# A change to a kernel

A Trainium2 kernel in raw Bass. Each change is traced through the code before it is run; then its result is given, and at the end why.

## The inputs

From the reference program:

~~~python
D_MODEL = 2048
BATCH = 1
SEQ = 512
DEPTH = 2
CHUNK = 64
N_MEM = 256
N_EVEN = (DEPTH + 1) // 2
N_ODD = DEPTH // 2
EPS = 1e-6
A_HEADS = 8
A_HEAD_DIM = 128
A_WIDTH = A_HEADS * A_HEAD_DIM
A_CONV = 4
B_HEADS = 8
B_QK_DIM = 64
B_QK_WIDTH = B_HEADS * 2 * B_QK_DIM
B_V_DIM = 2 * B_QK_DIM
B_WIDTH = B_HEADS * B_V_DIM
Q_BLOCK = 128
ROPE_THETA = 10000.0
C_WIDTH = D_MODEL
C_CONV = 3
M_HEADS = 4
M_HEAD_DIM = 128
M_WIDTH = M_HEADS * M_HEAD_DIM
AB_SIZES = (3 * A_WIDTH, A_WIDTH, A_HEADS, A_HEADS, B_QK_WIDTH, B_QK_WIDTH, B_WIDTH, B_WIDTH)
AB_IN = 4 * A_WIDTH + 2 * A_HEADS + 2 * B_QK_WIDTH + 2 * B_WIDTH
AB_OUT = A_WIDTH + B_WIDTH
kernel_name = 'hybrid_gdn_diffattn_shortconv_trunk'
_drawn_inputs = setup_inputs
def setup_inputs(seed: int = 0) -> dict:
    key = jax.random.key(seed)
    ks = jax.random.split(key, 22)
    f32 = jnp.float32
    def normal(k, shape, scale):
        return jax.random.normal(k, shape, f32) * scale
    def gain(k, shape):
        return 1.0 + normal(k, shape, 0.05)
    dt = jnp.exp(jax.random.uniform(ks[10], (N_EVEN, A_HEADS), f32, math.log(1e-3), math.log(1e-1)))
    return {
        'x': normal(ks[0], (BATCH, SEQ, D_MODEL), 1.0),
        'mem': normal(ks[1], (BATCH, N_MEM, D_MODEL), 1.0),
        'norm_pre': gain(ks[2], (DEPTH, D_MODEL)),
        'norm_post': gain(ks[3], (DEPTH, D_MODEL)),
        'xattn_norm_pre': gain(ks[4], (DEPTH, D_MODEL)),
        'xattn_norm_post': gain(ks[5], (DEPTH, D_MODEL)),
        'mem_norm': gain(ks[6], (DEPTH, D_MODEL)),
        'ab_w_in': normal(ks[7], (N_EVEN, D_MODEL, AB_IN), D_MODEL ** -0.5),
        'a_conv': normal(ks[8], (N_EVEN, A_CONV, 3 * A_WIDTH), A_CONV ** -0.5),
        'a_A_log': jnp.log(jax.random.uniform(ks[9], (N_EVEN, A_HEADS), f32, 1.0, 16.0)),
        'a_dt_bias': jnp.log(jnp.expm1(dt)),
        'a_out_norm': gain(ks[11], (N_EVEN, A_HEAD_DIM)),
        'b_lambda': normal(ks[12], (N_EVEN, 4, B_QK_DIM), 0.1),
        'b_out_norm': gain(ks[13], (N_EVEN, B_V_DIM)),
        'ab_w_out': normal(ks[14], (N_EVEN, AB_OUT, D_MODEL), AB_OUT ** -0.5),
        'c_w_in': normal(ks[15], (N_ODD, D_MODEL, 4 * C_WIDTH), D_MODEL ** -0.5),
        'c_conv': normal(ks[16], (N_ODD, C_CONV, C_WIDTH), C_CONV ** -0.5),
        'c_w_out': normal(ks[17], (N_ODD, C_WIDTH, D_MODEL), C_WIDTH ** -0.5),
        'm_w_q': normal(ks[18], (DEPTH, D_MODEL, 2 * M_WIDTH), D_MODEL ** -0.5),
        'm_w_kv': normal(ks[19], (DEPTH, D_MODEL, 2 * M_WIDTH), D_MODEL ** -0.5),
        'm_w_o': normal(ks[20], (DEPTH, M_WIDTH, D_MODEL), M_WIDTH ** -0.5),
    }
def setup_inputs(seed=0):
    import zlib
    import numpy as np
    out = dict(_drawn_inputs(seed))
    spreads = {}
    factors = {}
    for name, (base, spread) in spreads.items():
        noise = np.random.default_rng([zlib.crc32(name.encode()), seed]).standard_normal(out[name].shape)
        drawn = base * np.exp(spread * noise) if base else spread * noise
        out[name] = jnp.asarray(drawn.astype(out[name].dtype))
    for name, factor in factors.items():
        out[name] = (out[name] * factor).astype(out[name].dtype)
    return out
~~~

## The kernel

This version passes the check below. Parts that the changes do not touch are left out, as marked.

~~~python
import concourse.bass as bass
import concourse.mybir as mybir
import math
from contextlib import ExitStack
import numpy as np
F32, F32R = mybir.dt.float32, mybir.dt.float32r
ALU, ACT, AX = mybir.AluOpType, mybir.ActivationFunctionType, mybir.AxisListType
P = 128
T, D, MEM = 512, 2048, 256
KT = D // P
TT = T // P
EPS = 1e-6
HEADS, HD = 8, 128
QK = 64
MH = 4
CH = 64
LAM_INIT = 0.8 - 0.6 * math.exp(0.0)
AB_B = 4 * 1024 + 2 * HEADS
RAW_SLOTS, SPLIT_SLOTS = 4, 4
CW = 4 * 256
NEG = -1e30
BASE = 16
LEVELS = (16, 32)
AB_ITERS = 8
C_AB, P_AB = 0, 0
C_KV, P_KV = C_AB + 16 * AB_ITERS, P_AB + 4 * AB_ITERS
C_OUT0, P_OUT0 = C_KV + 32, P_KV + 8
C_Q0, P_Q0 = C_OUT0 + 32, P_OUT0 + 8
C_O0, P_O0 = C_Q0 + 16, P_Q0 + 4
C_C, P_C = C_O0 + 8, P_O0 + 8
C_OUT1, P_OUT1 = C_C + 128, P_C + 32
C_Q1, P_Q1 = C_OUT1 + 32, P_OUT1 + 8
C_O1, P_O1 = C_Q1 + 16, P_Q1 + 4
# ... lines 34 to 42 left out
PARAM = {}
# ... lines 44 to 55 left out
    def did(self, name=None):
        self.n += 1
        if name is not None:
            self.book[name] = self.n
        self.book["/"] = max(self.book.get("/", 0), self.n)
        return self.sem, 1
    def __call__(self, name, i=0):
        return self.sem, i * self.book.get("/", 0) + self.book.get(name, 1)
    def last(self):
        return self.sem, self.i * self.book.get("/", 0) + self.n
# ... lines 66 to 72 left out
def weighted(names, first, last, weights):
    at_, total = [0.0], sum(weights.get(n, weights.get(n[0], 1.0)) for n in names[:-1])
# ... lines 75 to 77 left out
def placed(names, first, places):
    at_ = [first]
    for n in names[:-1]:
        at_.append(at_[-1] + places.get(n, places.get(n[0])))
    assert at_[-1] < 64, at_
    return at_
D_PLACES = {"tr": 5, "dk": 6, "qb": 2, "vb": 2, "e1": 3, "e2": 8, "e5": 2, "p": 1, "y4": 3, "y5": 2, "uw": 2,
            "r": 1, "s0": 2, "s2": 2, "s4": 2, "s6": 2, "s": 1, "s7": 4}
B_REPLY = {"vt": 1.2, "a": 0.8, "a00": 2.0, "a10": 2.0, "b": 1.2, "b03": 1.8, "b13": 1.8, "f": 0.6}
D_SLOTS, B_SLOTS = placed(D_HOPS, 1, D_PLACES), weighted(B_HOPS, 18, 63, B_REPLY)
C_PLACES = {"s0": 5, "t": 0, "s": 2, "o": 2, "t3": 2}
C_SLOTS = placed(C_HOPS, 42, C_PLACES)
LAST_UNITS = ([(f, t) for f in (0, 1) for t in range(TT)] + [(f, t) for f in (2, 3) for t in (0, 1)]
# ... lines 91 to 100 stand in the diff
    return HEADS + 2 * (it - 4) + n if like >= 4 else 2 * it + n
START_SPLITS = {(0, 0): 0, (0, 1): 1, (1, 1): 2, (1, 3): 3, (2, 1): 4, (2, 3): 5, (3, 1): 6, (3, 3): 7}
def start_chunk(c):
    return (c % 2, 4 * (c // 2)) if c < 8 else (c // 4, 4 * (c % 4))
def opening_chunk(c):
# ... lines 106 to 108 left out
def hops_at(names, slots, lo, hi):
    return [n for n, s in zip(names, slots) if lo <= s < hi]
def build(nc, books, dram):
    ctx = ExitStack()
    with ctx:
        sb = lambda name, width, dt=F32: ctx.enter_context(nc.sbuf_tensor(name, [P, width], dt))
        sem = lambda name: ctx.enter_context(nc.semaphore(name))
        steps = lambda name: Steps(sem(name), books.setdefault(name, {}))
        X = sb("residual", KT * T)
        H_hi, H_lo = sb("input_hi", KT * T, F32R), sb("input_lo", KT * T, F32R)
        raw = sb("weights_raw", RAW_SLOTS * CW)
        w_hi, w_lo = sb("weights_hi", SPLIT_SLOTS * CW, F32R), sb("weights_lo", SPLIT_SLOTS * CW, F32R)
# ... lines 121 to 127 left out
        acc = [ctx.enter_context(nc.psum_tensor(f"acc{n}", [P, T], F32)) for n in range(4)]
        m01 = ctx.enter_context(nc.psum_tensor("m01", [P, 2, T], F32))
        m23 = ctx.enter_context(nc.psum_tensor("m23", [P, 2, T], F32))
        M = [m01[:, 0, :], m01[:, 1, :], m23[:, 0, :], m23[:, 1, :]]
        c_ = lambda name: const[:, CONST[name][0]:CONST[name][1]]
        p_ = lambda name: par[:, PARAM[name][0]:PARAM[name][1]]
        pcol = lambda name, k: par[:, bass.ds(PARAM[name][0] + k, 1)]
# ... lines 135 to 141 left out
        stat, powed, minus_half = cols(8), cols(8), cols(8)
# ... lines 143 to 176 left out
        v_feat = wk(2 * MEM)
        mem_sum, mem_part = v_feat[:, 0:MEM], v_feat[:, MEM:2 * MEM]
        kv_at = work_w - 4 * MH * MEM
        assert wk.end <= kv_at
        mk, mv = wk(2 * MH * MEM, kv_at), wk(2 * MH * MEM)
# ... lines 182 to 188 stand in the diff
        token_y = lambda f, t: Y[:, t * D + f * T:t * D + (f + 1) * T]
        token_x = lambda f, t: X.rearrange("p (k n) -> p k n", n=T)[:, 4 * f:4 * f + 4, t * P:(t + 1) * P]
        square_sums = beta[:, 0:4 * TT]
        uu, cu, cv, bb = cq[:, 0:2 * T], cq[:, 2 * T:4 * T], cz[:, 0:2 * T], cz[:, 2 * T:4 * T]
        bank = lambda pair, n, width=T: acc[2 * (pair % 2) + n][:, 0:width]
        head2 = lambda t: t.rearrange("p (h n) -> p h n", h=2)
# ... lines 195 to 203 left out
        xt = lambda k: X[:, bass.ds(k * T, T)]
        yt = lambda k: Y[:, bass.ds(k * T, T)]
# ... lines 206 to 213 left out
        hi_ready, lo_ready, chunk_used = sem("hi_ready"), sem("lo_ready"), sem("chunk_used")
        acc_free = sem("acc_free")
        blocks_out, blocks_in, inverse_out, inverse_in = (sem(n) for n in ("blocks_out", "blocks_in", "inverse_out", "inverse_in"))
        const_set = sem("const_set")
        SM, SA, SV, SG = steps("start_mm"), steps("start_act"), steps("start_vec"), steps("start_pool")
        EA, EV = steps("evac_act"), steps("evac_vec")
        GM, GA, GV, GG = steps("delta_mm"), steps("delta_act"), steps("delta_vec"), steps("delta_pool")
        BM, BA, BV, BG = steps("attn_mm"), steps("attn_act"), steps("attn_vec"), steps("attn_pool")
        MM, MA, MV, MG = steps("mem_mm"), steps("mem_act"), steps("mem_vec"), steps("mem_pool")
        OA, OG = steps("outproj_act"), steps("outproj_pool")
        ZA, ZV = steps("split_act"), steps("split_vec")
        NM, NA, NV, NG = steps("norm_mm"), steps("norm_act"), steps("norm_vec"), steps("norm_pool")
# ... lines 226 to 232 left out
        def _(sp):
# ... lines 234 to 312 left out
            def cross_loads(l):
                for c in range(16):
                    j, kt0 = opening_chunk(c)
# ... lines 316 to 339 left out
        def _(act):
            is_split = set()
            def split(g, n=0):
                if isinstance(n, int):
                    g, n = g + 16 * n, 0
                    if g >= CHUNKS or g in is_split:
                        return
                    is_split.add(g)
                c, s = g % RAW_SLOTS, g % SPLIT_SLOTS
                act.wait_ge(raw_in[c], 16 * (g // RAW_SLOTS + 1) + 16 * (16 // RAW_SLOTS) * n)
                if g >= SPLIT_SLOTS:
                    act.wait_ge(chunk_used, 16 * n + g - SPLIT_SLOTS + 1)
                act.activation(w_hi[:, s * CW:(s + 1) * CW], raw[:, c * CW:(c + 1) * CW], ACT.Copy)\
                    .then_inc(hi_ready, 1)
# ... lines 354 to 440 left out
            def attn(name, i):
# ... lines 442 to 455 left out
                elif name[0] == "a":
# ... lines 457 to 461 left out
                    if t < TT:
                        n = (t + 1) * P
                        act.wait_ge(*BV(f"nm{h}{t}", i))
                        for m in range(2):
                            act.activation(prob[:, m * T:m * T + n], M[m][:, 0:n], ACT.Exp, bias=nmx[:, m:m + 1],
                                           scale=QK ** -0.5, accum_out=ssum[:, m:m + 1])\
# ... lines 468 to 482 left out
            def tanh_conv(it, sec, n):
# ... lines 484 to 486 left out
                act.activation(tanh_t[:, n * T:(n + 1) * T], (qc, kc, vc)[sec][:, n * T:(n + 1) * T], ACT.Tanh,
                               scale=0.5).then_inc(*EA.did(f"t{sec}{n}"))
# ... lines 489 to 567 left out
            def take_values(q):
                l, j, pair = q // 4, q % 4, P_KV + q
                act.wait_ge(chunk_used, done_at(pair))
                act.wait_ge(acc_free, 2 * pair)
                act.wait_ge(*MG("pow"))
                for m in range(2):
                    v0 = (l * 2 + m) * MH * HD + 256 * (j - 2)
                    act.activation(mv[:, v0:v0 + 256], bank(pair, m, 256), ACT.Copy, scale=t2[:, m:m + 1])\
                        .then_inc(acc_free, 1)
            for c in range(32):
# ... lines 578 to 583 left out
                    attn("begin_k" if c else "begin", 3)
                for name in hops_at(B_HOPS, B_SLOTS, 2 * c, 2 * c + 2):
                    attn(name, 3)
                if c >= 24:
                    split_input(0, xt, C_OUT0, c - 24, c - 23)
# ... lines 589 to 621 stand in the diff
                    for h in (2 * n, 2 * n + 1):
                        act.wait_ge(acc_free, 2 * (P_Q[l] + 2 + n) + h % 2 + 1)
                        act.activation(zt(h), cz[:, h * T:(h + 1) * T], ACT.Tanh, scale=0.5).then_inc(*CA.did(f"zt{h}"))
                def outputs(n):
                    act.wait_ge(chunk_used, LAYERS_Q[l] + 13)
                    for h in (2 * n, 2 * n + 1):
                        act.wait_ge(*CV(f"y{h}", l))
                        act.activation(H_hi[:, h * T:(h + 1) * T], cq[:, h * T:(h + 1) * T], ACT.Copy)\
                            .then_inc(*CA.did(f"hi{h}"))
# ... lines 631 to 678 left out
            split_input(1, yt, C_OUT1, 12)
            out_phase(2, C_OUT1, P_OUT1, 4)
            norm(2)
            cross(1)
            def last_projection():
                for u, (f, t) in enumerate(LAST_UNITS):
                    if u in (0, 4, 8):
                        for c in (u // 2 + 2, u // 2 + 3):
                            split(C_O1 + c)
                    act.wait_ge(*FM(f"u{u}"))
# ... lines 689 to 695 stand in the diff
                        act.activation(xt(k), M[k % 4], ACT.Copy).then_inc(*FA.did(f"x{k}"))
            last_projection()
        @block.tensor
        def _(pe):
            def rows(out, col, n):
                for t in range(n):
                    last = pe.matmul(out(t), col(t).broadcast_to([P, P]), ident, start=True, stop=True)
                return last
            def chunk(g, pair, kt0, last_kt, width=T, hi=None, lo=None, ready=None, between=None, n=0):
                if isinstance(n, int):
                    g, pair, n = g + 16 * n, pair + 4 * n, 0
                s = g % SPLIT_SLOTS
                hi = hi or (lambda k: H_hi[:, k * T:(k + 1) * T])
                lo = lo or (lambda k: H_lo[:, k * T:(k + 1) * T])
                pe.wait_ge(lo_ready, 16 * n + g + 1)
                if kt0 == 0 and pair >= 2:
                    pe.wait_ge(acc_free, 2 * (pair - 1) + 8 * n)
                for k in range(4):
                    kt = kt0 + k
                    if ready is not None:
                        pe.wait_ge(*ready(kt))
                    for j in range(2):
                        o = s * CW + k * 256 + j * P
                        out = acc[2 * (pair % 2) + j][:, 0:width]
                        pe.matmul(out, w_hi[:, o:o + P], hi(kt), start=kt == 0, stop=False)
                        pe.matmul(out, w_hi[:, o:o + P], lo(kt), start=False, stop=False)
                        last = pe.matmul(out, w_lo[:, o:o + P], hi(kt), start=False, stop=kt == last_kt)
                    if k == 3:
                        last.then_inc(chunk_used, 1)
                    if between is not None:
                        between(k)
# ... lines 727 to 756 left out
            def delta(name, i):
# ... lines 758 to 807 left out
                elif name[0] == "r":
# ... lines 809 to 814 left out
                    for h in range(2):
                        at_ = (h * TT * 2 + c) * P
# ... lines 817 to 877 left out
            def ab_round(it, like):
                hop, i = (delta, it - 1) if like <= 4 else (attn, it - 5)
                names, slots = (D_HOPS, D_SLOTS) if like <= 4 else (B_HOPS, B_SLOTS)
                for c in range(16):
# ... lines 882 to 891 left out
                    j, kt0 = start_chunk(c) if like == 0 else (c // 4, 4 * (c % 4))
                    chunk(C_AB + 16 * like + c, P_AB + 4 * like + j, kt0, KT - 1, between=between,
                          ready=(lambda kt: SV(f"lo{kt}")) if like == 0 and c < 8 and c % 2 == 0 else None, n=it - like)
# ... lines 895 to 899 left out
            def value_chunk(g, pair, kt0, l, between):
# ... lines 901 to 904 left out
                for k in range(4):
                    kt = kt0 + k
# ... lines 907 to 916 left out
            def mem_rms(c, k):
                if (c, k) == (2, 2):
# ... lines 919 to 922 left out
                    last.then_inc(*MM.did("ss"))
                elif (c, k) == (3, 2):
                    pe.wait_ge(*MG("pow"))
                    rows(lambda m: acc[3][:, m * P:(m + 1) * P], lambda m: t2[:, m:m + 1], 2).then_inc(*MM.did("rows"))
            for c in range(32):
# ... lines 928 to 934 left out
                    pe.wait_ge(*MV("rms"))
                if c % 16 >= 8:
                    value_chunk(C_KV + c, P_KV + c // 4, 4 * (c % 4), l, between)
                    continue
# ... lines 939 to 969 stand in the diff
                        s = (g + n) % SPLIT_SLOTS
                        if half == 0:
                            pe.wait_ge(lo_ready, g + n + 1)
                            pe.wait_ge(acc_free, 2 * (pair + n - 1))
                        for kt in (2 * half, 2 * half + 1):
                            pe.wait_ge(*ready(kt))
                            x = slice(kt * T, (kt + 1) * T)
                            for j in range(2):
                                o = s * CW + kt * 256 + j * P
                                pe.matmul(bank(pair + n, j), w_hi[:, o:o + P], H_hi[:, x], start=kt == 0, stop=False)
                                pe.matmul(bank(pair + n, j), w_hi[:, o:o + P], H_lo[:, x], start=False, stop=False)
                                last = pe.matmul(bank(pair + n, j), w_lo[:, o:o + P], H_hi[:, x], start=False, stop=kt == 3)
                        if half == 1:
                            last.then_inc(chunk_used, 1)
            def out_phase(r, c0, p0, per, ready):
# ... lines 985 to 1007 stand in the diff
                        x = slice(kt * T, (kt + 1) * T)
                        at_ = lambda n, j: ((c0 + 2 * q + n) % SPLIT_SLOTS) * CW + k * 256 + j * P
                        pe.wait_ge(*high(kt))
                        if kt == KT - 1:
# ... lines 1012 to 1032 stand in the diff
                if (c, k) == (9, 2):
                    pe.wait_ge(*NV("sum", r))
                    for t in range(TT):
                        last = pe.matmul(M[0][:, t:t + 1], acc_sq[:, t * P:(t + 1) * P], ones, start=True, stop=True)
                    last.then_inc(*NM.did("ss2"))
                if (c, k) == (10, 0):
                    pe.wait_ge(*NG("pow2", r))
                    rows(lambda t: M[1][:, t * P:(t + 1) * P], lambda t: powed[:, t:t + 1], TT)\
                        .then_inc(*NM.did("rows2"))
            def cross(l, r):
                CM.round(l)
                def hop(name):
                    h = int(name[1])
                    if name[0] == "s":
                        pe.wait_ge(acc_free, 2 * (P_Q[l] + h // 2) + h % 2 + 1)
                        if h == 0:
                            pe.wait_ge(*NV("rs", r))
# ... lines 1050 to 1067 left out
                for c in range(8, 16):
# ... lines 1069 to 1072 left out
                    j, kt0 = opening_chunk(c)
# ... lines 1074 to 1076 left out
            def last_projection():
                def part(u, first, end):
                    f, t = LAST_UNITS[u]
                    s = (C_O1 + 2 * f) % SPLIT_SLOTS
                    at_ = slice(t * P, (t + 1) * P)
# ... lines 1082 to 1089 left out
                    for kt in range(first, end):
                        if u < 3:
                            pe.wait_ge(*CV(f"lo{kt}", 1))
                        hi, lo = (H[:, kt * T:(kt + 1) * T][:, at_] for H in (H_hi, H_lo))
# ... lines 1094 to 1098 left out
                def turned(k):
# ... lines 1100 to 1103 left out
                    for t in range(TT):
                        last = pe.transpose(M[k % 4][:, t * P:(t + 1) * P], xt(k)[:, t * P:(t + 1) * P], ident)
                        if t == 0 and k in (6, 14):
                            last.then_inc(chunk_used, 2)
                    last.then_inc(*FM.did(f"x{k}"))
                for u in range(3):
                    part(u, 0, 2)
                for u in range(len(LAST_UNITS)):
                    part(u, 2 if u < 3 else 0, 4)
# ... lines 1113 to 1121 stand in the diff
                for c in range(8 if first else 0, 16):
                    chunk(C_C + c, P_C + c // 4, 4 * (c % 4), KT - 1, n=n,
                          between=(lambda k: next_rms(1, c, k)) if first else None)
            conv_group(0, first=True)
# ... lines 1126 to 1132 stand in the diff
        def _(dve):
            TTO, STT, TS = dve.tensor_tensor, dve.scalar_tensor_tensor, dve.tensor_scalar
            is_split = set()
            def split(g, n=0):
                if isinstance(n, int):
                    g, n = g + 16 * n, 0
                    if g >= CHUNKS or g in is_split:
                        return
                    is_split.add(g)
                c, s = g % RAW_SLOTS, g % SPLIT_SLOTS
                dve.wait_ge(hi_ready, 16 * n + g + 1)
                TTO(w_lo[:, s * CW:(s + 1) * CW], raw[:, c * CW:(c + 1) * CW],
                    w_hi[:, s * CW:(s + 1) * CW].bitcast(F32), ALU.subtract).then_inc(lo_ready, 1)
            dve.wait_ge(params_in, 16)
            def start_low(k):
                dve.wait_ge(*SA(f"hi{k}"))
# ... lines 1149 to 1210 left out
            def delta(name, i):
# ... lines 1212 to 1215 left out
                def halve(s):
# ... lines 1217 to 1221 left out
                    for x in range(n):
                        below = low_n[:, x, 0:16 * s].rearrange("p (j i) -> p i j", i=BASE)[:, s:2 * s, :]
                        first = low_t[:, x, 0:16 * s].rearrange("p (j c) -> p c j", c=BASE)[:, 0:s, :]
# ... lines 1225 to 1382 left out
            def keep(it, sec, n):
                pair = P_AB + 4 * it + 1 + sec
# ... lines 1385 to 1480 left out
            def take_keys(q):
                l, j, pair = q // 4, q % 4, P_KV + q
# ... lines 1483 to 1486 left out
            def split_input(r, src, c0, first=0, end=KT):
# ... lines 1488 to 1491 left out
                for k in range(first, end):
                    dve.wait_ge(*ZA(f"hi{k}", r))
                    TTO(H_lo[:, k * T:(k + 1) * T], src(k), H_hi[:, k * T:(k + 1) * T].bitcast(F32), ALU.subtract)\
                        .then_inc(*ZV.did(f"lo{k}"))
            for c in range(32):
# ... lines 1497 to 1505 left out
                if c in (4, 8, 20, 24):
                    take_keys(c // 4 - 1)
                for name in hops_at(B_HOPS, B_SLOTS, 2 * c, 2 * c + 2):
                    attn(name, 3)
                if c >= 24:
# ... lines 1511 to 1565 stand in the diff
                    if w < 8:
                        dve.wait_ge(*NV.last())
                    TTO(Y[:, 0:w * T] if w > 1 else acc_sq, Y[:, 0:w * T], Y[:, w * T:2 * w * T], ALU.add)\
                        .then_inc(*NV.did("sum"))
                if c == 9:
                    dve.wait_ge(*NM("ss2", r))
                    TS(stat[:, 0:4], M[0][:, 0:4], 1.0 / D, EPS, ALU.mult, ALU.add).then_inc(*NV.did("stat2"))
            def next_rows(r):
                dve.wait_ge(*NM("rows2", r))
                dve.tensor_copy(rs[:, :], M[1]).then_inc(*NV.did("rs"))
                dve.wait_ge(*NV.last())
            def cross(l, r):
# ... lines 1578 to 1581 left out
                def take(n):
                    dve.wait_ge(chunk_used, LAYERS_Q[l] + opening_done(n))
                    for j in range(2):
                        dst = (cq, cz)[n // 2][:, (2 * (n % 2) + j) * T:(2 * (n % 2) + j + 1) * T]
                        if n < 2:
                            dve.tensor_copy(dst, bank(P_Q[l] + n, j)).then_inc(acc_free, 1)
                        else:
                            TTO(dst, bank(P_Q[l] + n, j), rs[:, :], ALU.mult).then_inc(acc_free, 1)
# ... lines 1590 to 1643 left out
            def last_projection():
# ... lines 1645 to 1652 left out
                def added(t):
                    dve.wait_ge(*FG(f"pow{t}"))
                    dve.wait_ge(*FV(f"g3{t}"))
                    for f in range(4):
                        y4 = token_y(f, t).rearrange("p (k n) -> p k n", n=P)
                        STT(out=y4, in0=y4, scalar=powed[:, t:t + 1], in1=token_x(f, t), op0=ALU.mult, op1=ALU.add)\
                            .then_inc(*FV.did(f"z{f}{t}"))
# ... lines 1660 to 1755 left out
        def _(pool):
            def power(src, dst, n):
                return pool.tensor_tensor(dst[:, 0:n], src[:, 0:n], minus_half[:, 0:n], ALU.pow)
# ... lines 1759 to 1772 left out
                pool.tensor_tensor(powed[:, 0:8], k_den, half, ALU.pow).then_inc(*GG.did("pow"))
# ... lines 1774 to 1783 left out
            def attention_pair(i):
# ... lines 1785 to 1790 left out
                for src, dst, tag in ((qc, qr, "q"), (kc, kr, "k")):
                    pool.tensor_tensor(head2(dst), head2(src), cos, ALU.mult).then_inc(*BG.did("cos_" + tag))
                if i == 3:
                    pool.wait_ge(*MV("stat"))
                    pool.tensor_tensor(t2[:, 0:2], t1[:, 0:2], minus_half[:, 0:2], ALU.pow).then_inc(*MG.did("pow"))
                for h in range(2):
                    pool.wait_ge(*BV(f"stat{h}", i))
                    power(stat, powed, 4).then_inc(*BG.did(f"pow{h}"))
# ... lines 1799 to 1801 left out
            for r in range(3):
                OG.round(r)
                NG.round(r)
                if r == 0:
                    pool.wait_ge(reloaded, 16 * KT)
                elif r == 2:
                    pool.wait_ge(*VV("y1", 7))
# ... lines 1809 to 1826 stand in the diff
                pool.wait_ge(*FV(f"stat{t}"))
                pool.tensor_tensor(powed[:, t:t + 1], stat[:, t:t + 1], minus_half[:, 0:1], ALU.pow).then_inc(*FG.did(f"pow{t}"))
def done_at(pair):
    for p0, c0, n, per in ((P_O1, C_O1, 8, 1), (P_Q1, C_Q1, 4, 4), (P_OUT1, C_OUT1, 8, 4), (P_C, C_C, 32, 4),
                           (P_O0, C_O0, 8, 1), (P_AB, C_AB, 52, 4)):
        if not isinstance(pair, int) or pair >= p0:
            return c0 + per * (pair - p0 + 1)
# ... lines 1834 to 1869 left out
    for final in (False, True):
# ... lines 1871 to 1878 left out
~~~

## The check

Each version is built for the chip and then run in the instruction-level simulator with its race detector on. The run must end, and the outputs must be finite and agree with the reference within bounds. A version can fail by a data race, a semaphore race, a deadlock, NaN or inf, wrong values, a read of memory that it has not written, or a refusal by the build. The simulator fills memory that was never written with NaN and refuses most reads of bytes that still belong to an earlier tile.

## Change 1, to the kernel above

~~~diff
--- before.py
+++ after.py
@@ -91,10 +91,11 @@
               + [(f, t) for t in (2, 3) for f in (2, 3)])
 PROJECTED_AFTER = 0
 AHEAD = 2
-ACT_AHEAD, VECTOR_AHEAD = (1, 6, 7, 11, 12), (5, 8, 9, 13, 14)
+ACT_AHEAD, VECTOR_AHEAD = (8, 9, 11, 13), (9, 10, 12, 14)
+HALF, EARLY = T // 2, 8
 def split_ahead(split, tiles_, k, c0):
     if k in tiles_:
-        split(c0 + tiles_.index(k) + 3)
+        split(c0 + tiles_.index(k) + 4)
 def ab_done(pair):
     return C_AB + 4 * (pair - P_AB + 1)
 def z_head(it, like, n):
@@ -182,7 +183,9 @@
         mem_in_sb = work[:, kv_at:kv_at + KT * MEM]
         Y, acc_sq, cq, cz = wk(KT * T, 0), wk(T), wk(MH * T), wk(MH * T)
         assert wk.end <= kv_at
-        sqt, rs_sq = cq[:, 0:2 * T], acc_sq
+        rs_sq = acc_sq
+        sqt = lambda k: cq[:, (k % 2 if k < 12 else k - 12) * T:((k % 2 if k < 12 else k - 12) + 1) * T]
+        token_half = lambda part: slice(part * HALF, (part + 1) * HALF)
         cp, cpt = Y[:, 0:2 * T], Y[:, 2 * T:4 * T]
         zt = lambda h: Y[:, (4 + h) * T:(5 + h) * T]
         gain = lambda f: (mk, mv)[f // 2][:, f % 2 * T:(f % 2 + 1) * T]
@@ -589,33 +592,59 @@
             take_values(7)
             def out_square(r, n, pair):
                 for j in range(2):
-                    final = (n, j) == (7, 1)
-                    act.wait_ge(*((chunk_used, done_at(pair)) if final else (acc_free, 2 * pair + j + 1)))
+                    act.wait_ge(acc_free, 2 * pair + j + 1)
                     if n:
                         act.wait_ge(*OG(f"a{2 * n + j - 2}", r))
-                    act.activation(sqt[:, j * T:(j + 1) * T], bank(pair, j) if final else yt(2 * n + j), ACT.Square)\
-                        .then_inc(*OA.did(f"s{2 * n + j}"))
+                    act.activation(sqt(2 * n + j), yt(2 * n + j), ACT.Square).then_inc(*OA.did(f"s{2 * n + j}"))
+            def last_square(r, part, pair):
+                for j in range(2):
+                    if part and j:
+                        act.wait_ge(chunk_used, done_at(pair))
+                    else:
+                        act.wait_ge(*NM(f"y{14 + j}{part}", r))
+                    act.activation(sqt(14 + j)[:, token_half(part)], bank(pair, j)[:, token_half(part)], ACT.Square)\
+                        .then_inc(*OA.did(f"s{14 + j}{part}"))
             def out_phase(r, c0, p0, per):
                 OA.round(r)
                 for n in range(8):
                     for c in range(per):
-                        split(c0 + per * n + c + 1)
+                        if c0 + per * n + c + 1 < c0 + 8 * per:
+                            split(c0 + per * n + c + 1)
                         if c == 0 and n:
                             out_square(r, n - 1, p0 + n - 1)
-                for c in (1, 2):
-                    split(c0 + 8 * per + c)
-                out_square(r, 7, p0 + 7)
+                if per == 1:
+                    for c in range(3):
+                        split(c0 + 8 + c)
+                last_square(r, 0, p0 + 7)
+                if per == 1:
+                    last_square(r, 1, p0 + 7)
+                    split(c0 + 8 + 3)
+                else:
+                    for c in range(2):
+                        split(c0 + 8 * per + c)
             def norm(r):
                 NA.round(r)
                 gain = ("x_pre", "norm_pre", "x_pre")[r]
-                layer = (0, 1, 1)[r]
+                layer, c0, last = (0, 1, 1)[r], (C_Q0, C_C, C_Q1)[r], (P_OUT0 + 7, P_O0 + 7, P_OUT1 + 7)[r]
+                def high(k, tag, part):
+                    act.wait_ge(*NG(f"x{k}{tag}", r))
+                    act.activation(H_hi[:, k * T:(k + 1) * T][:, part], xt(k)[:, part], ACT.Copy,
+                                   scale=pcol(gain, layer * KT + k)).then_inc(*NA.did(f"hi{k}{tag}"))
+                for k in range(2, EARLY):
+                    high(k, "a", token_half(0))
+                    if k == 3:
+                        split(c0 + 2)
+                    if k == 6:
+                        if r != 1:
+                            last_square(r, 1, last)
+                        split(c0 + 3)
                 for k in range(KT):
-                    act.wait_ge(*(NG(f"x{k}", r) if k > 1 else NV(f"x{k}", r)))
                     if k > 1:
-                        act.activation(H_hi[:, k * T:(k + 1) * T], xt(k), ACT.Copy, scale=pcol(gain, layer * KT + k))\
-                            .then_inc(*NA.did(f"hi{k}"))
+                        high(k, "b" if k < EARLY else "", token_half(1) if k < EARLY else slice(0, T))
+                    else:
+                        act.wait_ge(*NV(f"x{k}b", r))
                     act.activation(yt(k), xt(k), ACT.Square).then_inc(*NA.did(f"sq{k}"))
-                    split_ahead(split, ACT_AHEAD, k, (C_Q0, C_C, C_Q1)[r])
+                    split_ahead(split, ACT_AHEAD, k, c0)
             def cross(l):
                 CA.round(l)
                 def gate(n):
@@ -689,7 +718,7 @@
                     if u > 1:
                         pf, pt = LAST_UNITS[u - 2]
                         act.wait_ge(*FA(f"s{pf}{pt}"))
-                    act.activation(sqt[:, (u % 2) * T:(u % 2 + 1) * T], acc[u % 4][:, :], ACT.Square,
+                    act.activation(sqt(u % 2), acc[u % 4][:, :], ACT.Square,
                                    accum_out=square_sums[:, 4 * t + f:4 * t + f + 1]).then_inc(*FA.did(f"s{f}{t}"))
                     for k in (2 * u, 2 * u + 1) if u < 8 else ():
                         act.wait_ge(*FM(f"x{k}"))
@@ -939,31 +968,53 @@
                 chunk(C_KV + c, P_KV + c // 4, 4 * (c % 4), KT - 1, width=MEM, between=between,
                       ready=(lambda kt: MV(f"lo{l}{kt}")) if c % 16 < 4 else None,
                       hi=lambda k: mem_h(H_hi, l, k), lo=lambda k: mem_h(H_lo, l, k))
-            def ss_part(part, first, final):
-                for t in range(TT):
+            def ss_part(part, first, tiles_=range(TT)):
+                for t in tiles_:
                     last = pe.matmul(M[0][:, t:t + 1], part[:, t * P:(t + 1) * P], ones, start=first and t == 0,
-                                     stop=final, skip_group_check=True)
+                                     stop=True, skip_group_check=True)
                 return last
-            def last_chunk(g, pair, kt0, last_kt, r):
-                s = g % SPLIT_SLOTS
-                pe.wait_ge(lo_ready, g + 1)
-                if kt0 == 0:
-                    pe.wait_ge(acc_free, 2 * (pair - 1))
-                for j in range(2):
-                    for k in range(4):
-                        kt = kt0 + k
-                        o = s * CW + k * 256 + j * P
-                        x = slice(kt * T, (kt + 1) * T)
-                        pe.matmul(bank(pair, j), w_hi[:, o:o + P], H_hi[:, x], start=kt == 0, stop=False)
-                        pe.matmul(bank(pair, j), w_hi[:, o:o + P], H_lo[:, x], start=False, stop=False)
-                        last = pe.matmul(bank(pair, j), w_lo[:, o:o + P], H_hi[:, x], start=False, stop=kt == last_kt)
-                    if j == 0:
-                        last.then_inc(*NM.did("last0"))
-                    else:
-                        last.then_inc(chunk_used, 1)
-                    if j == int(last_kt < KT - 1):
-                        pe.wait_ge(*OG("a13", r))
-                        ss_part(acc_sq, True, False)
+            def last_sums(r, part):
+                for k in (14, 15):
+                    pe.wait_ge(*OA(f"s{k}{part}", r))
+                    last = ss_part(sqt(k), False, (2 * part, 2 * part + 1))
+                last.then_inc(*NM.did(f"ss{part}"))
+            def norm_rows(r, part):
+                pe.wait_ge(*NG(f"pow{part}", r))
+                rows(lambda t: M[1][:, (2 * part + t) * P:(2 * part + t + 1) * P],
+                     lambda t: powed[:, 2 * part + t:2 * part + t + 1], 2).then_inc(*NM.did(f"rows{part}"))
+            def whole_sums(r):
+                pe.wait_ge(*OG("a11", r))
+                ss_part(acc_sq, True)
+                for k in (12, 13):
+                    pe.wait_ge(*OA(f"s{k}", r))
+                    ss_part(sqt(k), False)
+            def last_pair(g, pair, per, r):
+                pe.wait_ge(acc_free, 2 * (pair - 1))
+                for part in range(2):
+                    for c in range(per):
+                        s = (g + c) % SPLIT_SLOTS
+                        if part == 0:
+                            pe.wait_ge(lo_ready, g + c + 1)
+                        for j in range(2):
+                            out = bank(pair, j)[:, token_half(part)]
+                            for k in range(4):
+                                kt, o = 4 * c + k, s * CW + k * 256 + j * P
+                                hi, lo = (H[:, kt * T:(kt + 1) * T][:, token_half(part)] for H in (H_hi, H_lo))
+                                pe.matmul(out, w_hi[:, o:o + P], hi, start=part == 0 and kt == 0, stop=False,
+                                          skip_group_check=True)
+                                pe.matmul(out, w_hi[:, o:o + P], lo, start=False, stop=False, skip_group_check=True)
+                                last = pe.matmul(out, w_lo[:, o:o + P], hi, start=False, stop=kt == 4 * per - 1,
+                                                 skip_group_check=True)
+                            if part and j:
+                                last.then_inc(chunk_used, 1)
+                            elif c == per - 1:
+                                last.then_inc(*NM.did(f"y{14 + j}{part}"))
+                            if part == 0 and c == per - 1 and j == int(per == 1):
+                                whole_sums(r)
+                            if part and (c, j) == (0, 0):
+                                last_sums(r, 0)
+                            if part and (c, j) == ((1, 0) if per > 1 else (0, 1)):
+                                norm_rows(r, 0)
             def two_chunks(g, pair, ready):
                 for half in range(2):
                     for n in range(2):
@@ -985,23 +1036,40 @@
                 NM.round(r)
                 if per == 1:
                     two_chunks(c0, p0, ready)
-                for n in range(0 if per > 1 else 2, 8):
+                for n in range(0 if per > 1 else 2, 7):
                     for c in range(per):
-                        if n == 7 and c == per - 1:
-                            last_chunk(c0 + per * n + c, p0 + n, 4 * c, 4 * per - 1, r)
-                        else:
-                            chunk(c0 + per * n + c, p0 + n, 4 * c, 4 * per - 1, ready=ready if n == 0 else None)
-            def norm(r):
-                pe.wait_ge(*OA("s14", r))
-                ss_part(sqt[:, 0:T], False, False)
-                pe.wait_ge(*OA("s15", r))
-                ss_part(sqt[:, T:2 * T], False, True).then_inc(*NM.did("ss"))
-                pe.wait_ge(*NG("pow", r))
-                rows(lambda t: M[1][:, t * P:(t + 1) * P], lambda t: powed[:, t:t + 1], TT).then_inc(*NM.did("rows"))
+                        chunk(c0 + per * n + c, p0 + n, 4 * c, 4 * per - 1, ready=ready if n == 0 else None)
+                last_pair(c0 + 7 * per, p0 + 7, per, r)
             def opening(r, c0, p0):
-                high = lambda kt: NA(f"hi{kt}", r) if kt > 1 else NV(f"hi{kt}", r)
-                pe.wait_ge(acc_free, 2 * p0)
-                for q in range(4):
+                for part, tag in enumerate("ab"):
+                    for q, n in ((0, 0), (0, 1), (1, 0), (1, 1)):
+                        if part == 0:
+                            pe.wait_ge(lo_ready, c0 + 2 * q + n + 1)
+                            if q == 0:
+                                pe.wait_ge(acc_free, 2 * (p0 - 1 + n))
+                        for k in range(4):
+                            kt = 4 * q + k
+                            hi, lo = (H[:, kt * T:(kt + 1) * T][:, token_half(part)] for H in (H_hi, H_lo))
+                            at_ = [((c0 + 2 * q + n) % SPLIT_SLOTS) * CW + k * 256 + j * P for j in range(2)]
+                            out = [bank(p0 + n, j)[:, token_half(part)] for j in range(2)]
+                            if n == 0:
+                                pe.wait_ge(*(NA(f"hi{kt}{tag}", r) if kt > 1 else NV(f"hi{kt}{tag}", r)))
+                            for j in range(2):
+                                pe.matmul(out[j], w_hi[:, at_[j]:at_[j] + P], hi, start=part == 0 and kt == 0, stop=False,
+                                          skip_group_check=True)
+                                pe.matmul(out[j], w_lo[:, at_[j]:at_[j] + P], hi, start=False, stop=False,
+                                          skip_group_check=True)
+                            if n == 0:
+                                pe.wait_ge(*NV(f"lo{kt}{tag}", r))
+                            for j in range(2):
+                                last = pe.matmul(out[j], w_hi[:, at_[j]:at_[j] + P], lo, start=False, stop=False,
+                                                 skip_group_check=True)
+                        if part:
+                            last.then_inc(chunk_used, 1)
+                        elif q == 0:
+                            (last_sums, norm_rows)[n](r, 1)
+                high = lambda kt: NA(f"hi{kt}", r)
+                for q in (2, 3):
                     pe.wait_ge(lo_ready, c0 + 2 * q + 2)
                     for k in range(4):
                         kt = 4 * q + k
@@ -1012,21 +1080,26 @@
                             pe.wait_ge(*NV(f"lo{kt}", r))
                             for n, j in ((0, 0), (0, 1), (1, 0), (1, 1)):
                                 o = at_(n, j)
-                                pe.matmul(bank(p0 + n, j), w_hi[:, o:o + P], H_hi[:, x], start=False, stop=False)
-                                pe.matmul(bank(p0 + n, j), w_lo[:, o:o + P], H_hi[:, x], start=False, stop=False)
-                                last = pe.matmul(bank(p0 + n, j), w_hi[:, o:o + P], H_lo[:, x], start=False, stop=True)
+                                pe.matmul(bank(p0 + n, j), w_hi[:, o:o + P], H_hi[:, x], start=False, stop=False,
+                                          skip_group_check=True)
+                                pe.matmul(bank(p0 + n, j), w_lo[:, o:o + P], H_hi[:, x], start=False, stop=False,
+                                          skip_group_check=True)
+                                last = pe.matmul(bank(p0 + n, j), w_hi[:, o:o + P], H_lo[:, x], start=False, stop=True,
+                                                 skip_group_check=True)
                                 if j == 1:
                                     last.then_inc(chunk_used, 1)
                             continue
                         for n, j in ((0, 0), (0, 1), (1, 0), (1, 1)):
                             o = at_(n, j)
-                            pe.matmul(bank(p0 + n, j), w_hi[:, o:o + P], H_hi[:, x], start=kt == 0, stop=False)
-                            pe.matmul(bank(p0 + n, j), w_lo[:, o:o + P], H_hi[:, x], start=False, stop=False)
+                            pe.matmul(bank(p0 + n, j), w_hi[:, o:o + P], H_hi[:, x], start=False, stop=False,
+                                      skip_group_check=True)
+                            pe.matmul(bank(p0 + n, j), w_lo[:, o:o + P], H_hi[:, x], start=False, stop=False,
+                                      skip_group_check=True)
                         pe.wait_ge(*NV(f"lo{kt}", r))
                         for n, j in ((0, 0), (0, 1), (1, 0), (1, 1)):
                             o = at_(n, j)
-                            last = pe.matmul(bank(p0 + n, j), w_hi[:, o:o + P], H_lo[:, x], start=False,
-                                             stop=kt == KT - 1)
+                            last = pe.matmul(bank(p0 + n, j), w_hi[:, o:o + P], H_lo[:, x], start=False, stop=False,
+                                             skip_group_check=True)
                             if k == 3 and j == 1:
                                 last.then_inc(chunk_used, 1)
             def next_rms(r, c, k):
@@ -1113,9 +1186,7 @@
                     for k in (2 * u, 2 * u + 1) if u < 8 else ():
                         turned(k)
             out_phase(0, C_OUT0, P_OUT0, 4, lambda kt: ZV(f"lo{kt}", 0))
-            norm(0)
             cross(0, 0)
-            norm(1)
             def conv_group(n, first=False):
                 if first:
                     opening(1, C_C, P_C)
@@ -1126,7 +1197,6 @@
             with pe.Fori(1, 8) as n:
                 conv_group(n)
             out_phase(2, C_OUT1, P_OUT1, 4, lambda kt: ZV(f"lo{kt}", 1))
-            norm(2)
             cross(1, 2)
             last_projection()
         @block.vector
@@ -1511,55 +1581,82 @@
                     split_input(0, xt, C_OUT0, c - 24, c - 23)
             def out_phase(r, c0, p0, per):
                 def take(n):
-                    if n < 7:
-                        dve.wait_ge(chunk_used, done_at(p0 + n))
+                    dve.wait_ge(chunk_used, done_at(p0 + n))
                     for j in range(2):
-                        if n == 7:
-                            dve.wait_ge(*(OA("s15", r) if j else NM("last0", r)))
                         dve.tensor_copy(yt(2 * n + j), bank(p0 + n, j)).then_inc(acc_free, 1)
                 for n in range(8):
                     for c in range(per):
-                        split(c0 + per * n + c + 1)
+                        if c0 + per * n + c + 1 < c0 + 8 * per:
+                            split(c0 + per * n + c + 1)
                         if c == 0 and n:
                             take(n - 1)
-                for c in (1, 2):
-                    split(c0 + 8 * per + c)
-                take(7)
+                if per == 1:
+                    for c in range(3):
+                        split(c0 + 8 + c)
+            def take_last(r, part):
+                pair = (P_OUT0 + 7, P_O0 + 7, P_OUT1 + 7)[r]
+                for j in range(2):
+                    dve.wait_ge(*(OA(f"s15{part}", r) if j else NM(f"y14{part}", r)))
+                    dve.tensor_copy(yt(14 + j)[:, token_half(part)], bank(pair, j)[:, token_half(part)])\
+                        .then_inc(*((acc_free, 1) if part else NV.did()))
             def norm(r):
                 NV.round(r)
-                dve.wait_ge(*NM("ss", r))
-                TS(stat[:, 0:4], M[0][:, 0:4], 1.0 / D, EPS, ALU.mult, ALU.add).then_inc(*NV.did("stat"))
-                dve.wait_ge(*NM("rows", r))
                 post = ("norm_post", "x_post", "norm_post", "x_post")[r]
                 pre = ("x_pre", "norm_pre", "x_pre", None)[r]
                 layer, next_layer = r // 2, (0, 1, 1, 1)[r]
-                def scaled(k):
-                    STT(out=yt(k), in0=yt(k), scalar=pcol(post, layer * KT + k), in1=M[1], op0=ALU.mult, op1=ALU.mult)\
-                        .then_inc(*NV.did(f"y{k}"))
-                def whole(k):
-                    dve.wait_ge(*NV(f"y{k}", r))
-                    TTO(xt(k), xt(k), yt(k), ALU.add).then_inc(*NV.did(f"x{k}"))
+                c0 = (C_Q0, C_C, C_Q1)[r]
+                def stat_of(part):
+                    dve.wait_ge(*NM(f"ss{part}", r))
+                    o = slice(2 * part, 2 * part + 2)
+                    TS(stat[:, o], M[0][:, o], 1.0 / D, EPS, ALU.mult, ALU.add).then_inc(*NV.did(f"stat{part}"))
+                def scaled(k, tag, part):
+                    STT(out=yt(k)[:, part], in0=yt(k)[:, part], scalar=pcol(post, layer * KT + k), in1=M[1][:, part],
+                        op0=ALU.mult, op1=ALU.mult).then_inc(*NV.did(f"y{k}{tag}"))
+                def whole(k, tag, part):
+                    dve.wait_ge(*NV(f"y{k}{tag}", r))
+                    TTO(xt(k)[:, part], xt(k)[:, part], yt(k)[:, part], ALU.add).then_inc(*NV.did(f"x{k}{tag}"))
                     dve.wait_ge(*NV.last())
-                    TS(H_hi[:, k * T:(k + 1) * T], xt(k), pcol(pre, next_layer * KT + k), None, ALU.mult)\
-                        .then_inc(*NV.did(f"hi{k}"))
-                    low(k)
-                def low(k):
-                    dve.wait_ge(*(NA(f"hi{k}", r) if k > 1 else NV.last()))
-                    STT(out=H_lo[:, k * T:(k + 1) * T], in0=xt(k), scalar=pcol(pre, next_layer * KT + k),
-                        in1=H_hi[:, k * T:(k + 1) * T].bitcast(F32), op0=ALU.mult, op1=ALU.subtract)\
-                        .then_inc(*NV.did(f"lo{k}"))
-                dve.wait_ge(acc_free, 2 * (P_OUT0 + 8, P_O0 + 8, P_OUT1 + 8, P_O1 + 8)[r])
-                scaled(0)
-                whole(0)
-                scaled(1)
-                scaled(2)
-                whole(1)
-                for k in range(3, KT + 2):
-                    if k < KT:
-                        scaled(k)
-                    if k == 3 or k > 4:
-                        low(k - 1 if k == 3 else k - 2)
-                    split_ahead(split, VECTOR_AHEAD, k, (C_Q0, C_C, C_Q1)[r])
+                    TS(H_hi[:, k * T:(k + 1) * T][:, part], xt(k)[:, part], pcol(pre, next_layer * KT + k), None, ALU.mult)\
+                        .then_inc(*NV.did(f"hi{k}{tag}"))
+                    low(k, tag, part)
+                def low(k, tag, part):
+                    dve.wait_ge(*(NA(f"hi{k}{tag}", r) if k > 1 else NV.last()))
+                    STT(out=H_lo[:, k * T:(k + 1) * T][:, part], in0=xt(k)[:, part], scalar=pcol(pre, next_layer * KT + k),
+                        in1=H_hi[:, k * T:(k + 1) * T][:, part].bitcast(F32), op0=ALU.mult, op1=ALU.subtract)\
+                        .then_inc(*NV.did(f"lo{k}{tag}"))
+                take_last(r, 0)
+                stat_of(0)
+                if r == 1:
+                    take_last(r, 1)
+                    split(c0 + 3)
+                else:
+                    split(c0)
+                for part, end in enumerate((EARLY, KT)):
+                    tile_ = lambda k: (k, "ab"[part] if k < EARLY else "", token_half(part) if k < EARLY else slice(0, T))
+                    if part:
+                        split(c0 + 3)
+                        stat_of(1)
+                    dve.wait_ge(*NM(f"rows{part}", r))
+                    scaled(*tile_(0))
+                    whole(*tile_(0))
+                    scaled(*tile_(1))
+                    scaled(*tile_(2))
+                    whole(*tile_(1))
+                    if part == 0:
+                        split(c0 + 1)
+                    for k in range(3, end + 2):
+                        if k == EARLY and part:
+                            dve.wait_ge(acc_free, 2 * (P_OUT0 + 8, P_O0 + 8, P_OUT1 + 8)[r])
+                        if k < end:
+                            scaled(*tile_(k))
+                        if k == 3 or k > 4:
+                            low(*tile_(k - 1 if k == 3 else k - 2))
+                        if part:
+                            split_ahead(split, VECTOR_AHEAD, k, c0)
+                        elif k == 5 and r != 1:
+                            take_last(r, 1)
+                        elif k == 6:
+                            split(c0 + 2)
                 dve.wait_ge(*NA("sq15", r))
             def sum_squares(r, c):
                 for w in {7: (8,), 8: (4, 2, 1)}.get(c, ()):
@@ -1809,18 +1906,22 @@
                 else:
                     pool.wait_ge(*NM("ss2", r - 1))
                 pool.memset(acc_sq, 0.0).then_inc(*OG.did())
-                for k in range(KT - 2):
+                for k in range(KT - 4):
                     pool.wait_ge(*OA(f"s{k}", r))
                     pool.wait_ge(*OG.last())
-                    pool.tensor_tensor(acc_sq, acc_sq, sqt[:, (k % 2) * T:(k % 2 + 1) * T], ALU.add)\
-                        .then_inc(*OG.did(f"a{k}"))
-                pool.wait_ge(*NV("stat", r))
-                power(stat, powed, 4).then_inc(*NG.did("pow"))
-                for k in range(KT):
-                    if k < 2:
-                        continue
-                    pool.wait_ge(*NV(f"y{k}", r))
-                    pool.tensor_tensor(xt(k), xt(k), yt(k), ALU.add).then_inc(*NG.did(f"x{k}"))
+                    pool.tensor_tensor(acc_sq, acc_sq, sqt(k), ALU.add).then_inc(*OG.did(f"a{k}"))
+                def added(k, tag, part):
+                    pool.wait_ge(*NV(f"y{k}{tag}", r))
+                    pool.tensor_tensor(xt(k)[:, part], xt(k)[:, part], yt(k)[:, part], ALU.add)\
+                        .then_inc(*NG.did(f"x{k}{tag}"))
+                for part, tag in enumerate("ab"):
+                    o = slice(2 * part, 2 * part + 2)
+                    pool.wait_ge(*NV(f"stat{part}", r))
+                    pool.tensor_tensor(powed[:, o], stat[:, o], minus_half[:, o], ALU.pow).then_inc(*NG.did(f"pow{part}"))
+                    for k in range(2, EARLY):
+                        added(k, tag, token_half(part))
+                for k in range(EARLY, KT):
+                    added(k, "", slice(0, T))
                 pool.wait_ge(*NV("stat2", r))
                 power(stat, powed, 4).then_inc(*NG.did("pow2"))
             for t in range(TT):
~~~

### Trace

**Step 1. The diff, hunk by hunk.**
- Constants: new `ACT_AHEAD`, `VECTOR_AHEAD`, `HALF` = 256, `EARLY` = 8. `split_ahead` starts at chunk +4.
- `sqt` becomes a function: k<12 alternates two slots of `cq`, and 12..15 get slots 0..3.
- ACT: `last_square` squares the last pair by token half. `out_phase` splits fewer chunks ahead. `norm` runs tiles 2..7 by half, with `last_square(r, 1, last)` inside the loop when `r != 1`.
- PE: `last_pair`, `last_sums` and `norm_rows` write acc banks, M[0] and M[1] by halves; `whole_sums` takes all the tiles. `opening` runs its first eight tiles by halves.
- DVE: `take_last` and `stat_of` are new. `norm` is a two-part loop, with `take_last(r, 1)` at k == 5 when `r != 1`.
- Pool: sums 12 squares instead of 14, then does powers and residual adds by half.

**Step 2. `sqt` slots.** Slots 0 and 1 serve k = 0..11. k = 12 and 13 reuse slots 0 and 1 once ACT has waited `OG(f"a{2 * n + j - 2}")`, which is a10 and a11. k = 14 and 15 take slots 2 and 3, which Pool does not read in this phase. PE reads 12..15 after `OA(s..)`. Pool's loop ends at a11, which is what `whole_sums` waits for. No overlap appears here.

**Step 3. Written bits in the last pair.** Does part 1 with `start=False` find stale bits? The first matmul of each j has start=True at part 0, kt 0. The Trainium skill's page on PSUM says this clears the bits of the whole 2 KiB bank, so columns 256:512 overwrite first and then add. In M[0], `first and t == 0` clears once and the later columns overwrite. The values hold.

**Step 4. Acc banks in `opening`.** P_Q0 = 48. Pair 48 uses acc[0..1] after `acc_free` ≥ 94, when pairs up to 46 are released. Pair 49 uses acc[2..3] after ≥ 96, when pair 47 is released. Pair 47 is released only by `take_last(r, 1)`, so its place in DVE's order matters.

**Step 5. M[1] between halves.** Can PE write rows1 while DVE reads the first half? `norm_rows(r, 1)` waits `NG pow1`, which follows `NV stat1`. DVE issues stat1 after every part 0 `scaled`. The bank is ordered by that chain.

**Step 6. Round 0 up to rows0.** With per = 4, PE completes y140 and y150. ACT does s140 and s150, then PE does `last_sums(0, 0)` after part 1, c 0, j 0. DVE runs `take_last(0, 0)`, then `stat_of(0)`. Pool does pow0. PE does rows0 at (1, 0). ACT splits c0 once chunk 0 of the pair is used, and DVE splits c0 after it. Nothing here needs a later event.

**Step 7. Round 0, tiles 2..7 of half a.** The question is whether s151 is produced before its waiter blocks the producer.
- DVE issues `scaled(0)`, `whole(0)`, `scaled(1)`, `scaled(2)`, `whole(1)`, `split(c0 + 1)`.
- k = 3: `scaled(3)`, `low(2)`. k = 4: `scaled(4)`.
- k = 5: `scaled(5)`, `low(3)`, then `elif k == 5 and r != 1: take_last(r, 1)`.
- `take_last(0, 1)` copies j = 0 after y141. For j = 1 it waits `OA(f"s15{part}", r)`, that is s151. OA counts s0..s13, s140, s150, s141, s151, so the value is 18.
- Only ACT issues s151, in `last_square(r, 1, last)`. For r = 0 that call sits in `norm` under `if k == 6`, after `high(k, "a", token_half(0))` of the same trip.
- `high(6, "a")` starts with `act.wait_ge(*NG(f"x{k}{tag}", r))`, that is x6a. NG counts pow0, x2a, x3a, x4a, x5a, x6a, so the value is 6.
- Pool issues x6a in `added(6, "a", ...)` after `NV(f"y{k}{tag}", r)`, that is y6a.
- y6a comes from `scaled(6)`, which DVE issues only in trip k = 6, behind the k = 5 wait.

The circle is DVE at s151, ACT at x6a, Pool at y6a, and then DVE again.

**Step 8. Could a count let one of these waits through early?** NV in round 0 runs: two from `take_last(0, 0)`, stat0, y0a, x0a, hi0a, lo0a, y1a, y2a, x1a, hi1a, lo1a, y3a, lo2a, y4a, y5a, lo3a, y6a. So y6a is 18 and DVE has issued only 17. Every round traces the same NV order, since the part 1 `take_last` increments `acc_free` in all rounds. `__call__` returns `book[name]` plus `i` times `book["/"]`, and the book keeps one number for each name. Pool's NG order and ACT's OA order are also the same in every round, because per = 1 still gives s140, s150, s141, s151. No smaller value exists, and the circle stands on every schedule.

**Step 9. PE in the meantime.** PE takes hi and lo of tiles 0..3 and then waits in `last_sums(0, 1)` for s141, which is also behind ACT's `high(6)`. It cannot supply anything to the circle.

**Step 10. Round 1, NM order.** With per = 4 the order is y140, y150, ss0, rows0, y141. With per = 1, `c == per - 1` holds at c = 0, so y141 is issued third, then ss0, then rows0. `did` keeps one number per name, and round 2's survives when DVE is traced: ss0 = 3. In round 1 `stat_of(0)` would therefore be met by y141 and read M[0] with `last_sums(1, 0)` still unordered on the same bank. That is a data race, but it lies after round 0.

**Step 11. Operands.** The new half-width slices are dense, and each matmul output stays in one bank. Pool touches only `acc_sq`, `sqt`, X, Y, `stat` and `powed`, all SBUF. No refusal is seen.

**Step 12. Weighing.** Two faults stand. The round 0 circle among DVE, ACT and Pool is certain and is met first. The round 1 count mismatch on M[0] comes later and would not be reached. The forecast is a hang in the first `norm`, with DVE waiting for s151.

Verdict before the run: it deadlocks (chance of passing: 3 in 100).

### Result

The version failed with a data race.

~~~text
PsumBankConflict: PSUM bank conflict (core 0): Activation READ(acc2) and the earlier DVE READ(acc2) both use PSUM bank 2, partitions 0-31, and nothing orders them: the earlier instruction is DVE instruction #1045 and engine Activation is only synchronized with DVE instructions through #1044.
Prior Instruction I-14405 : DVE TensorCopy wait:S[norm_mm]>=1 out=[dt.float32@work_set+7168:[[17024, 128], [1, 256]]] in=[dt.float32@acc2_set:[[512, 128], [1, 256]]]  update:S[norm_vec]++1
Current Instruction I-2279 : ACT Activation wait:S[norm_mm]>=1 out=[dt.float32@work_set+9728:[[17024, 128], [1, 256]]] in=[dt.float32@acc2_set:[[512, 128], [1, 256]], 0, 1, 0] func=ActivationFunctionType.Square  update:S[outproj_act]++1
~~~

## Trying a fix

`last_square(0, 0, ...)` on ACT and `take_last(0, 0)` on DVE both read acc2 for j = 0 behind the same `norm_mm` >= 1 (y140). Only j = 1 lets DVE wait for ACT's square; the new `NM(f"y14{part}", r)` wait leaves j = 0 unordered. DVE must wait for `s14` too, in both parts. The same slip: `last_pair` part 1 writes acc2 and acc3 while part 0 is still being read, since another column half is the same bank. PE needs each part 0 copy's `NV` count. Steps 7 and 10 also stand: ACT must issue s151 one trip earlier, and y141 must leave NM so that ss0 and rows0 keep one number for per = 4 and per = 1; `chunk_used` replaces it.

~~~diff
--- before.py
+++ after.py
@@ -599,5 +599,5 @@
             def last_square(r, part, pair):
                 for j in range(2):
-                    if part and j:
+                    if part:
                         act.wait_ge(chunk_used, done_at(pair))
                     else:
@@ -635,7 +635,7 @@
                     if k == 3:
                         split(c0 + 2)
+                    if k == 5 and r != 1:
+                        last_square(r, 1, last)
                     if k == 6:
-                        if r != 1:
-                            last_square(r, 1, last)
                         split(c0 + 3)
                 for k in range(KT):
@@ -997,4 +997,6 @@
                             pe.wait_ge(lo_ready, g + c + 1)
                         for j in range(2):
+                            if part and c == 0:
+                                pe.wait_ge(*NV(f"t{14 + j}", r))
                             out = bank(pair, j)[:, token_half(part)]
                             for k in range(4):
@@ -1008,5 +1010,5 @@
                             if part and j:
                                 last.then_inc(chunk_used, 1)
-                            elif c == per - 1:
+                            elif part == 0 and c == per - 1:
                                 last.then_inc(*NM.did(f"y{14 + j}{part}"))
                             if part == 0 and c == per - 1 and j == int(per == 1):
@@ -1597,7 +1599,7 @@
                 pair = (P_OUT0 + 7, P_O0 + 7, P_OUT1 + 7)[r]
                 for j in range(2):
-                    dve.wait_ge(*(OA(f"s15{part}", r) if j else NM(f"y14{part}", r)))
+                    dve.wait_ge(*OA(f"s{14 + j}{part}", r))
                     dve.tensor_copy(yt(14 + j)[:, token_half(part)], bank(pair, j)[:, token_half(part)])\
-                        .then_inc(*((acc_free, 1) if part else NV.did()))
+                        .then_inc(*((acc_free, 1) if part else NV.did(f"t{14 + j}")))
             def norm(r):
                 NV.round(r)
~~~

Each bank of the last pair now passes from PE to ACT to DVE and back to PE for part 1. The s151 circle opens, because `high(5, "a")` needs only y5a, which DVE issues before `take_last`. NM runs y140, y150, ss0, rows0, ss1, rows1 in every round, and NV keeps its totals. The new PE wait needs only part 0 events, so no new circle appears. Left-out lines and the reuse of `cq` slots 2 and 3 remain the risk; passing is likelier than not. Chance of passing: 77 in 100.

The patched version passed the check.

The run shows no race or bank conflict in the patched kernel as a whole in the simulator; it was not run on a chip. The patch cures the fault. The `k == 5` hunk, the part 1 waits on `t14` and `t15` and the dropped y141 were not tested alone, and no message reported the faults they are for. It gives up some overlap: PE's part 1 now waits for the part 0 copies, and ACT's part 1 square of j = 0 waits for the whole pair.

## Why change 1 failed

The deciding rule comes from the Trainium skill's page on PSUM: two engines on one bank and quadrant need an order, even for two reads. Before the change ACT waited for `acc_free` and squared `yt` for j = 0, and DVE waited for s15 for j = 1.

A chip can be harmed too: the page measured ScalarE-read with VectorE-read collisions, with error 1004 and mostly wrong data.

The trace in hindsight. No step compared ACT's and DVE's reads of the last pair, or PE's part 1 writes with the part 0 reads of the same banks. Step 4 looked only at the release towards `opening`, and Step 6 closed with "Nothing here needs a later event", which tests progress, not exclusion. Putting `last_square` beside `take_last` at j = 0 shows one shared wait, y140, on one bank, met before the norm loop.

The circle of Steps 7 to 9 recounts correctly (s151 = 18, x6a = 6, y6a = 18, DVE at 17) but lies later and was not reached. Step 12 ranked it first although the bank conflict precedes it.

Step 10 also stands, not reached: in round 1 the order is y140, y150, y141, ss0, against a booked ss0 of 3.

Two smaller slips did not decide the case. Step 1's "splits fewer chunks ahead" holds for ACT only with per = 4; with per = 1 ACT splits four chunks past its own phase, where it split three before. Step 11's list for Pool leaves out `minus_half`, which Pool reads too.

To carry over. When a change splits the hand-over of a PSUM bank, list every engine that touches that bank, and look first at those that wait for the same producer count. Accesses by two engines to one bank and 32-partition quadrant need an order, direct or through other waits, even when both are reads or touch different columns; the producer's next write there needs one too.
